# Longer background delays before the score matmuls of the product-key query stage and before the class-count matmuls of the list builder

A Trainium2 kernel in Tile, reviewed for correctness before it was run.

## The reference

~~~python
import math
import jax, jax.numpy as jnp
from jax import lax
import numpy as np
D_MODEL = 2048
BATCH = 1
SEQ = 256
DEPTH = 1
D_MIX = D_MODEL
GM_GROUPS = 8
GM_DIM = 128
GM_WIDTH = GM_GROUPS * GM_DIM
CHUNK = 128
NA_HEADS = 16
HEAD_DIM = 64
NA_WIDTH = NA_HEADS * HEAD_DIM
IN_WIDTH = 2 * GM_WIDTH + 3 * NA_WIDTH
GRID_W = 64
NA_ROWS = 8
NA_COLS = 16
N_KEYS = 128
N_EXPERTS = N_KEYS * N_KEYS
PEER_HEADS = 8
PEER_QDIM = 256
PEER_QHALF = PEER_QDIM // 2
PEER_TOPK = 16
PEER_CHUNK = 128
ALPHA = (2.0 * DEPTH) ** 0.25
BETA = (8.0 * DEPTH) ** -0.25
LN_EPS = 1e-5
kernel_name = "hymba_gmlp_natten_peer_deepnorm"
def _layernorm(x, g, b):
    xf = x.astype(jnp.float32)
    mu = jnp.mean(xf, axis=-1, keepdims=True)
    var = jnp.mean(jnp.square(xf - mu), axis=-1, keepdims=True)
    y = (xf - mu) * lax.rsqrt(var + LN_EPS)
    return (y * g.astype(jnp.float32) + b.astype(jnp.float32)).astype(x.dtype)
def _spatial_gating(u, v, v_g, v_b, w_s, b_s):
    B, S, _ = u.shape
    v = _layernorm(v, v_g, v_b)
    v = v.reshape(B, S // CHUNK, CHUNK, GM_GROUPS, GM_DIM)
    sv = jnp.einsum('gpq,bnqgc->bnpgc', w_s, v) + b_s.T[None, None, :, :, None]
    return u * sv.reshape(B, S, GM_WIDTH)
def _neighbourhood_attention(q, k, v, rpb):
    B, S = q.shape[0], q.shape[1]
    rows = S // GRID_W
    kr = min(NA_ROWS, rows)
    def to_grid(t):
        return t.reshape(B, rows, GRID_W, NA_HEADS, HEAD_DIM).transpose(0, 3, 1, 2, 4)
    qg, kg, vg = to_grid(q), to_grid(k), to_grid(v)
    col_start = np.clip(np.arange(GRID_W) - NA_COLS // 2, 0, GRID_W - NA_COLS)
    col_idx = col_start[:, None] + np.arange(NA_COLS)[None, :]
    col_off = col_idx - np.arange(GRID_W)[:, None] + (NA_COLS - 1)
    scale = HEAD_DIM ** -0.5
    def row_block(r):
        rs = jnp.clip(r - kr // 2, 0, rows - kr)
        q_r = lax.dynamic_index_in_dim(qg, r, axis=2, keepdims=False)
        k_w = lax.dynamic_slice_in_dim(kg, rs, kr, axis=2)[:, :, :, col_idx]
        v_w = lax.dynamic_slice_in_dim(vg, rs, kr, axis=2)[:, :, :, col_idx]
        row_off = rs + jnp.arange(kr) - r + (NA_ROWS - 1)
        bias = jnp.take(rpb, row_off, axis=1)[:, :, col_off]
        s = (jnp.einsum('bhcd,bhicjd->bhcij', q_r, k_w).astype(jnp.float32) * scale
             + bias.transpose(0, 2, 1, 3)[None].astype(jnp.float32))
        p = jax.nn.softmax(s.reshape(B, NA_HEADS, GRID_W, kr * NA_COLS), axis=-1)
        p = p.reshape(s.shape).astype(v.dtype)
        return jnp.einsum('bhcij,bhicjd->bhcd', p, v_w)
    out = lax.map(row_block, jnp.arange(rows))
    return out.transpose(1, 0, 3, 2, 4).reshape(B, S, NA_WIDTH)
def _peer(x, wq, subkeys, u_tab, v_tab):
    B, S, D = x.shape
    T = B * S
    xf = x.reshape(T, D)
    q = (xf @ wq).reshape(T, PEER_HEADS, 2, PEER_QHALF).astype(jnp.float32)
    s = jnp.einsum('thpk,hpnk->thpn', q, subkeys.astype(jnp.float32))
    top_s, top_i = lax.top_k(s, PEER_TOPK)
    cand_s = top_s[:, :, 0, :, None] + top_s[:, :, 1, None, :]
    cand_i = top_i[:, :, 0, :, None] * N_KEYS + top_i[:, :, 1, None, :]
    best_s, pos = lax.top_k(cand_s.reshape(T, PEER_HEADS, PEER_TOPK * PEER_TOPK), PEER_TOPK)
    idx = jnp.take_along_axis(cand_i.reshape(T, PEER_HEADS, PEER_TOPK * PEER_TOPK), pos, axis=-1)
    gate = jax.nn.softmax(best_s, axis=-1).astype(x.dtype)
    nb = T // PEER_CHUNK
    idx = idx.reshape(nb, PEER_CHUNK, PEER_HEADS * PEER_TOPK)
    gate = gate.reshape(nb, PEER_CHUNK, PEER_HEADS * PEER_TOPK)
    xc = xf.reshape(nb, PEER_CHUNK, D)
    def apply_experts(args):
        xb, ib, gb = args
        h = jnp.einsum('td,tkd->tk', xb, u_tab[ib])
        w = gb * jax.nn.gelu(h, approximate=False)
        return jnp.einsum('tk,tkd->td', w, v_tab[ib])
    y = lax.map(apply_experts, (xc, idx, gate))
    return y.reshape(B, S, D)
def setup_inputs(seed: int = 0) -> dict:
    key = jax.random.key(seed)
    ks = jax.random.split(key, 24)
    f32 = jnp.float32
    nrm = lambda k, shape, s: jax.random.normal(k, shape, f32) * s
    L = DEPTH
    x = jax.random.normal(ks[0], (BATCH, SEQ, D_MODEL), f32)
    w_in_gm_qk = nrm(ks[1], (L, D_MODEL, 2 * GM_WIDTH + 2 * NA_WIDTH), D_MODEL ** -0.5)
    w_in_val = nrm(ks[2], (L, D_MODEL, NA_WIDTH), BETA * D_MODEL ** -0.5)
    w_in = jnp.concatenate([w_in_gm_qk, w_in_val], axis=-1)
    b_in = nrm(ks[3], (L, IN_WIDTH), 0.01)
    v_norm_g = 1.0 + nrm(ks[4], (L, GM_WIDTH), 0.02)
    v_norm_b = nrm(ks[5], (L, GM_WIDTH), 0.01)
    w_spatial = nrm(ks[6], (L, GM_GROUPS, CHUNK, CHUNK), CHUNK ** -0.5)
    b_spatial = 1.0 + nrm(ks[7], (L, GM_GROUPS, CHUNK), 0.01)
    rpb = nrm(ks[8], (L, NA_HEADS, 2 * NA_ROWS - 1, 2 * NA_COLS - 1), 0.02)
    w_out = nrm(ks[9], (L, D_MIX, D_MODEL), BETA * D_MIX ** -0.5)
    b_out = nrm(ks[10], (L, D_MODEL), 0.01)
    ln1_g = 1.0 + nrm(ks[11], (L, D_MODEL), 0.02)
    ln1_b = nrm(ks[12], (L, D_MODEL), 0.01)
    peer_wq = nrm(ks[13], (L, D_MODEL, PEER_HEADS * PEER_QDIM), D_MODEL ** -0.5)
    peer_subkeys = nrm(ks[14], (L, PEER_HEADS, 2, N_KEYS, PEER_QHALF), PEER_QHALF ** -0.5)
    peer_u = nrm(ks[15], (L, N_EXPERTS, D_MODEL), D_MODEL ** -0.5)
    peer_v = nrm(ks[16], (L, N_EXPERTS, D_MODEL), BETA * PEER_HEADS ** -0.5)
    ln2_g = 1.0 + nrm(ks[17], (L, D_MODEL), 0.02)
    ln2_b = nrm(ks[18], (L, D_MODEL), 0.01)
    return {"x": x, "w_in": w_in, "b_in": b_in, "v_norm_g": v_norm_g, "v_norm_b": v_norm_b,
            "w_spatial": w_spatial, "b_spatial": b_spatial, "rpb": rpb,
            "w_out": w_out, "b_out": b_out, "ln1_g": ln1_g, "ln1_b": ln1_b,
            "peer_wq": peer_wq, "peer_subkeys": peer_subkeys, "peer_u": peer_u, "peer_v": peer_v,
            "ln2_g": ln2_g, "ln2_b": ln2_b}
def reference(x, w_in, b_in, v_norm_g, v_norm_b, w_spatial, b_spatial, rpb,
              w_out, b_out, ln1_g, ln1_b, peer_wq, peer_subkeys, peer_u, peer_v,
              ln2_g, ln2_b):
    B, S, _ = x.shape
    for l in range(DEPTH):
        h = x @ w_in[l] + b_in[l]
        gm = jax.nn.gelu(h[..., :2 * GM_WIDTH], approximate=False)
        u, v = gm[..., :GM_WIDTH], gm[..., GM_WIDTH:]
        a_out = _spatial_gating(u, v, v_norm_g[l], v_norm_b[l], w_spatial[l], b_spatial[l])
        qkv = h[..., 2 * GM_WIDTH:].reshape(B, S, 3, NA_HEADS, HEAD_DIM)
        b_out_na = _neighbourhood_attention(qkv[:, :, 0], qkv[:, :, 1], qkv[:, :, 2], rpb[l])
        mix = jnp.concatenate([a_out, b_out_na], axis=-1) @ w_out[l] + b_out[l]
        x = _layernorm(ALPHA * x + mix, ln1_g[l], ln1_b[l])
        ffn = _peer(x, peer_wq[l], peer_subkeys[l], peer_u[l], peer_v[l])
        x = _layernorm(ALPHA * x + ffn, ln2_g[l], ln2_b[l])
    return x
_first_inputs = setup_inputs
def setup_inputs(seed=0):
    import zlib
    import numpy as np
    out = dict(_first_inputs(seed))
    spreads = {}
    factors = {'b_in': 6.117,
     'v_norm_g': 7.808,
     'v_norm_b': 8.0,
     'b_spatial': 8.0,
     'rpb': 8.0,
     'b_out': 4.85,
     'ln1_b': 4.177,
     'ln2_g': 2.829,
     'ln2_b': 5.683}
    for name, (base, spread) in spreads.items():
        noise = np.random.default_rng([zlib.crc32(name.encode()), seed]).standard_normal(out[name].shape)
        drawn = base * np.exp(spread * noise) if base else spread * noise
        out[name] = __import__('jax').numpy.asarray(drawn.astype(out[name].dtype))
    for name, factor in factors.items():
        out[name] = (out[name] * factor).astype(out[name].dtype)
    return out
_narrow_inputs = setup_inputs
def setup_inputs(seed=0):
    out = dict(_narrow_inputs(seed))
    wider = {'v_norm_g': 3.86,
     'v_norm_b': 6.24,
     'b_spatial': 6.41,
     'rpb': 12.0,
     'b_out': 3.39,
     'ln2_g': 3.19,
     'ln2_b': 3.18}
    for name, times in wider.items():
        mean = out[name].mean()
        out[name] = (mean + times * (out[name] - mean)).astype(out[name].dtype)
    return out
_drawn_inputs = setup_inputs
def setup_inputs(seed=0):
    import zlib
    import numpy as np
    out = dict(_drawn_inputs(seed))
    spreads = {}
    factors = {}
    for name, (base, spread) in spreads.items():
        noise = np.random.default_rng([zlib.crc32(name.encode()), seed]).standard_normal(out[name].shape)
        drawn = base * np.exp(spread * noise) if base else spread * noise
        out[name] = __import__('jax').numpy.asarray(drawn.astype(out[name].dtype))
    for name, factor in factors.items():
        out[name] = (out[name] * factor).astype(out[name].dtype)
    return out
~~~

## The kernel before

This version passed the check below.

Parts that the change does not touch are left out, as marked.

~~~python
from contextlib import ExitStack
import numpy as np
import concourse.bass as bass
import concourse.tile as tile
from concourse import mybir
from concourse._compat import with_exitstack
F32 = mybir.dt.float32
F32R = mybir.dt.float32r
I32 = mybir.dt.int32
BF16 = mybir.dt.bfloat16
U32 = mybir.dt.uint32
AF = mybir.ActivationFunctionType
OP = mybir.AluOpType
AX = mybir.AxisListType
P = 128
T = 256
D = 2048
KD = D // P
GRP = 8
NH = 16
HD = 64
PH = 8
TK = 16
NKEY = 128
ALPHA = 2.0 ** 0.25
EPS = 1e-5
LOW = -3.0e38
RAW_BUFS = 5
LOOK = 3
MORE = 4
DENSE = 3
CAP = (49, 28, 28)
FIRST = (0, CAP[0], CAP[0] + CAP[1])
NB = sum(CAP)
VBUFS = 5
NONE = 128.0 * 200
LAST = 3
HEAD = 3
KEPT1 = 2
EARLY = 0
VEC_PER_UNIT = 0.64
# ... lines 42 to 46 left out
def tile_encoder_block(ctx: ExitStack, tc: tile.TileContext, a, out):
    nc = tc.nc
    vec, act, pool, pe = nc.vector, nc.scalar, nc.gpsimd, nc.tensor
    const = ctx.enter_context(tc.tile_pool(name="const", bufs=1))
    xsp = ctx.enter_context(tc.tile_pool(name="xsp", bufs=1))
    rawp = ctx.enter_context(tc.tile_pool(name="rawp", bufs=RAW_BUFS))
    hlp = ctx.enter_context(tc.tile_pool(name="hlp", bufs=LOOK + 1))
    dram = ctx.enter_context(tc.tile_pool(name="dram", bufs=1, space=bass.MemoryType.DRAM))
    psp = ctx.enter_context(tc.tile_pool(name="psp", bufs=1, space=bass.MemoryType.PSUM))
    ctx.enter_context(tc.manual_schedule())
    def bank(i):
        return psp.tile([P, 512], F32, name=f"bank{i}", tag=f"bank{i}")
    def const_tile(shape, name, dt=F32):
        return const.tile(shape, dt, name=name, tag=name)
# ... lines 61 to 80 left out
    def emit_load():
# ... lines 82 to 84 left out
        raws[r] = [rawp.tile([P, 1024], F32, name="raw", tag="raw"), 2]
# ... lines 86 to 91 left out
    def emit_split():
# ... lines 93 to 100 left out
        if units[n].dest:
            H, L = units[n].dest()
        else:
# ... lines 104 to 107 left out
            H = p.tile([P, 512], F32R, name="H", tag="H")
            L = p.tile([P, 512], F32R, name="L", tag="L")
# ... lines 110 to 148 left out
    def run_units(upto):
        while state["mm"] < upto:
# ... lines 151 to 162 left out
            H, L = HL.pop(n)
# ... lines 164 to 172 left out
    def new_x():
        xs["X"] = xsp.tile([P, KD, 2, T], F32R, name="xHL", tag="xHL")
# ... lines 175 to 202 left out
    prem = pre_stack.enter_context(tc.tile_pool(name="prem", bufs=1))
    mixH = prem.tile([P, KD, T], F32R, name="mixH")
    mixL = prem.tile([P, KD, T], F32R, name="mixL")
    res = prem.tile([P, 2, D], F32, name="res")
    q_stack = ExitStack()
    preq = q_stack.enter_context(tc.tile_pool(name="preq", bufs=1))
    qT = preq.tile([P, GRP, T], F32, name="qT")
    kT = preq.tile([P, GRP, T], F32, name="kT")
    val = preq.tile([P, 2, 1024], F32, name="val")
    vg = preq.tile([P, 2, 1024], F32, name="vg")
    uT = preq.tile([P, GRP, T], F32, name="uT")
    wsT = preq.tile([P, GRP, P], F32, name="wsT")
    bsb = preq.tile([P, GRP, P], F32, name="bsb")
    vng = preq.tile([P, 1024], F32, name="vng")
    vnb = preq.tile([P, 1024], F32, name="vnb")
# ... lines 218 to 223 left out
    def halves(ps, then):
        t = const.tile([P, T], F32, name="half", tag="w", bufs=3)
# ... lines 226 to 234 left out
    def k_finish(b):
        def f(ps):
            halves(ps, lambda p, t: vec.scalar_tensor_tensor(kT[:, b, :], p, binT[:, 8 + b:9 + b], t,
                                                             op0=OP.add, op1=OP.add))
            if b == 0:
                add_bg("att1", pause(4))
            for h in range(2):
                add_bg("att%d" % h, attention(h, 2 * b + h))
# ... lines 243 to 249 left out
    def moving_units(cg, dest, after):
# ... lines 251 to 257 left out
        for k in range(KD):
            def pre(k=k):
                if k == 0:
                    st[0], st[1] = next_bank(), next_bank()
                    st["b"] = preq.tile([P, 512], F32, name="brow", tag="brow", bufs=1)
                    nc.sync.dma_start(st["b"], row_bcast(a["b_row"][cg], 512))
            us.append(Unit(
                moving_unit(lambda tb, k=k: xs["H"][:, k, tb * P:(tb + 1) * P],
                            lambda tb, k=k: xs["L"][:, k, tb * P:(tb + 1) * P],
                            lambda tb: st[tb], k == 0, k == KD - 1),
                pre=pre, post=fin if k == KD - 1 else None))
        return us
    def ln_scale(st, n):
        mv = const.tile([P, 2], F32, name="mv", tag="mv", bufs=2)
        vec.bn_aggr(mv, st[:, :n, :])
        sd = const.tile([P, 1], F32, name="sd", tag="sd", bufs=2)
        act.activation(sd, mv[:, 1:2], AF.Sqrt, bias=epst, scale=1.0)
        rs = const.tile([P, 1], F32, name="rs", tag="rs", bufs=2)
        vec.reciprocal(rs, sd)
        return mv, rs
    att_stack = ExitStack()
    attp = att_stack.enter_context(tc.tile_pool(name="attp", bufs=2))
    biases = {}
    def load_bias(h):
        if h < NH and h not in biases:
            t = attp.tile([P, 2, T], F32, name="abias", tag="abias", bufs=3)
            nc.sync.dma_start(t, a["bias"][h])
            biases[h] = t
    def attention(lane, h):
        j, o = h // 2, HD * (h % 2)
        sb, tb_ = (3, 4) if lane == 0 else (5, 6)
        load_bias(h)
        bt = biases[h]
        sc = bank(sb)
        for qb in range(2):
            pe.matmul(sc[:, qb * T:(qb + 1) * T], lhsT=qT[o:o + HD, j, qb * P:(qb + 1) * P],
                      rhs=kT[o:o + HD, j, :], start=True, stop=True)
        yield
        s2 = attp.tile([P, 2, T], F32, name="s2", tag="s2")
        mx = attp.tile([P, 2], F32, name="mx", tag="mx")
        sm = attp.tile([P, 2], F32, name="sm", tag="sm")
        for qb in range(2):
            vec.tensor_tensor_reduce(out=s2[:, qb, :], in0=sc[:, qb * T:(qb + 1) * T], in1=bt[:, qb, :],
                                     scale=1.0, scalar=LOW, op0=OP.add, op1=OP.max, accum_out=mx[:, qb:qb + 1])
        nm = attp.tile([P, 2], F32, name="nm", tag="nm")
        vec.tensor_scalar(nm, mx, -1.0, None, op0=OP.mult)
        load_bias(h + 2)
        yield
        for qb in range(2):
            act.activation(s2[:, qb, :], s2[:, qb, :], AF.Exp, bias=nm[:, qb:qb + 1], scale=1.0,
                           accum_out=sm[:, qb:qb + 1])
        yield
        rc = attp.tile([P, 2], F32, name="rc", tag="rc")
        vec.reciprocal(rc, sm)
        for qb in range(2):
            vec.tensor_scalar(s2[:, qb, :], s2[:, qb, :], rc[:, qb:qb + 1], None, op0=OP.mult)
        yield
        tp = bank(tb_)
        for qb in range(2):
            for kb in range(2):
                pe.transpose(tp[:, kb * T + qb * P:kb * T + (qb + 1) * P], s2[:, qb, kb * P:(kb + 1) * P], ident)
        yield
        pT = attp.tile([P, 2, T], F32, name="pT", tag="pT")
        act.activation(pT.rearrange("p k q -> p (k q)"), tp, AF.Copy)
        yield
        pv = bank(tb_)
        for kb in range(2):
            pe.matmul(pv[o:o + HD, :T], lhsT=val[:, kb, h * HD:(h + 1) * HD], rhs=pT[:, kb, :],
                      start=kb == 0, stop=kb == 1)
        yield
        act.activation(mixH[o:o + HD, GRP + j, :], pv[o:o + HD, :T], AF.Copy)
        yield
        vec.tensor_tensor(mixL[o:o + HD, GRP + j, :], pv[o:o + HD, :T],
                          mixH[o:o + HD, GRP + j, :].bitcast(F32), op=OP.subtract)
    def pause(n):
        for _ in range(n):
            yield
    def v_norm():
        for tb in range(2):
            act.activation(vg[:, tb, :], vg[:, tb, :], AF.Gelu)
        yield
        yield
        mr = []
        for tb in range(2):
            st = const.tile([P, 2, 6], F32, name="bst", tag="bst", bufs=2)
            for c in range(2):
                vec.bn_stats(st[:, c, :], vg[:, tb, c * 512:(c + 1) * 512])
                yield
            mr.append(ln_scale(st, 2))
        for tb in range(2):
            mv, rs = mr[tb]
            for c in range(2):
                s = slice(c * 512, (c + 1) * 512)
                vec.scalar_tensor_tensor(vg[:, tb, s], vg[:, tb, s], mv[:, 0:1], vng[:, s],
                                         op0=OP.subtract, op1=OP.mult)
                yield
                vec.scalar_tensor_tensor(vg[:, tb, s], vg[:, tb, s], rs, vnb[:, s], op0=OP.mult, op1=OP.add)
                yield
        yield from pause(12)
        for g in range(GRP):
            yield from spatial(g)
    def spatial(g):
        ps = bank(5 + g % 2)
        for n in range(2):
            pe.matmul(ps[:, n * P:(n + 1) * P], lhsT=vg[:, n, g * P:(g + 1) * P], rhs=wsT[:, g, :],
                      start=True, stop=True)
        yield
        sv = attp.tile([P, 2, P], F32, name="sv", tag="sv")
        vec.tensor_tensor(sv, ps[:, :T].rearrange("p (n q) -> p n q", n=2),
                          bsb[:, None, g, :].to_broadcast([P, 2, P]), op=OP.add)
        mx = attp.tile([P, T], F32, name="mixraw", tag="mixraw")
        vec.tensor_tensor(mx, sv.rearrange("p n q -> p (n q)"), uT[:, g, :], op=OP.mult)
        yield
        act.activation(mixH[:, g, :], mx, AF.Copy)
        yield
        vec.tensor_tensor(mixL[:, g, :], mx, mixH[:, g, :].bitcast(F32), op=OP.subtract)
        yield
    mixps = {}
    def wout_units(dcs, held=0):
        us = []
        for k in range(KD):
            keep = k >= KD - held
            for dc in dcs:
                def pre(k=k, dc=dc):
                    if k == 0:
                        for tb in range(2):
                            mixps[tb, dc] = bank((0, 1, 2, 7, 3, 4, 5, 6)[dc * 2 + tb])
                def mm(H, L, k=k, dc=dc, keep=keep):
                    def part(tbs):
                        moving_unit(lambda tb: mixH[:, k, tb * P:(tb + 1) * P],
                                    lambda tb: mixL[:, k, tb * P:(tb + 1) * P],
                                    lambda tb: mixps[tb, dc], k == 0, k == KD - 1, tbs)(H, L)
                    if keep:
                        part((0,))
                        fin["rest1"].append(lambda: part((1,)))
                    else:
                        part((0, 1))
                us.append(Unit(
                    mm, pre=pre,
                    dest=(lambda k=k: [lnp.tile([P, 512], F32R, name="%s%d" % (q, k)) for q in ("wH", "wL")]) if keep else None,
                    post=(lambda dc=dc: add_bg("mix", mix_done(dc))) if k == KD - 1 and not held else None))
        return us
    def mix_done(dc, tbs=(0, 1)):
        for tb in tbs:
            s = res[:, tb, dc * 512:(dc + 1) * 512]
            vec.tensor_tensor(s, mixps[tb, dc], s, op=OP.add)
            yield
            vec.bn_stats(x1st[tb][:, dc, :], s)
            yield
    x1st = {}
    scores = {}
    top = {}
    got = {}
    seen = {}
    def wq_finish(b):
        def f(ps):
            qs = topp.tile([P, T], F32, name="qs", tag="qs", bufs=2)
            halves(ps, lambda p, t: vec.tensor_tensor(qs, p, t, op=OP.add))
            def later():
                yield
                sp = bank(6)
                for tb in range(2):
                    pe.matmul(sp[:, tb * P:(tb + 1) * P], lhsT=qs[:, tb * P:(tb + 1) * P], rhs=subT[:, b, :],
                              start=True, stop=True)
                yield
                act.activation(scores["s"][:, :, b, :], sp[:, :T].rearrange("p (t n) -> p t n", t=2), AF.Copy)
                if b % 2 == 1:
                    for tb in range(2):
                        add_bg("topk", topk(tb, b // 2))
                yield
            add_bg("score", later())
        return f
    def count_seen(tb, h, c, A, B):
        yield from pause(5)
        for k in range(PH):
            pe.matmul(seen[tb][:, :NKEY], lhsT=A[:, k, :], rhs=B[:, k, :], start=h == 0 and c == 0 and k == 0,
                      stop=h == PH - 1 and c == 1 and k == PH - 1)
        got["seen"] = got.get("seen", 0) + 1
        yield
    def topk(tb, h):
        def tile_(shape, name, dt=F32):
            return topp.tile(shape, dt, name=name, tag="%s%d" % (name, tb), bufs=1)
        tv, ti, tif = tile_([P, 2, TK], "tv"), tile_([P, 2, TK], "ti", U32), tile_([P, 2, TK], "tif")
        for p in range(2):
            s = scores["s"][:, tb, 2 * h + p, :]
            s2 = tile_([P, NKEY], "s2k")
            vec.max(tv[:, p, 0:8], s)
            vec.max_index(ti[:, p, 0:8], tv[:, p, 0:8], s)
            vec.match_replace(out=s2, in_to_replace=tv[:, p, 0:8], in_values=s, imm_value=LOW)
            yield 0.7
            vec.max(tv[:, p, 8:16], s2)
            vec.max_index(ti[:, p, 8:16], tv[:, p, 8:16], s2)
            yield 0.5
        vec.tensor_copy(tif, ti)
        cand, cand2 = tile_([P, TK, TK], "cand"), tile_([P, TK * TK], "cand2")
        vec.tensor_tensor(cand, tv[:, 0, :, None].to_broadcast([P, TK, TK]),
                          tv[:, 1, None, :].to_broadcast([P, TK, TK]), op=OP.add)
        yield 0.45
        cf = cand.rearrange("p a b -> p (a b)")
        best = top["best"][:, tb, h, :]
        pos = tile_([P, TK], "pos", U32)
        vec.max(best[:, 0:8], cf)
        vec.max_index(pos[:, 0:8], best[:, 0:8], cf)
        yield 0.7
        vec.match_replace(out=cand2, in_to_replace=best[:, 0:8], in_values=cf, imm_value=LOW)
        vec.max(best[:, 8:16], cand2)
        yield 0.7
        vec.max_index(pos[:, 8:16], best[:, 8:16], cand2)
        pp = tile_([P, 2, TK], "pp", U32)
        vec.tensor_scalar(pp[:, 0, :], pos, 4, None, op0=OP.logical_shift_right)
        vec.tensor_scalar(pp[:, 1, :], pos, 15, None, op0=OP.bitwise_and)
        pf = tile_([P, 2, TK], "pf")
        vec.tensor_copy(pf, pp)
        yield 0.65
        for p in range(2):
            oh = cand if p == 0 else cand2.rearrange("p (a b) -> p a b", b=TK)
            vec.tensor_tensor(oh, pf[:, p, :, None].to_broadcast([P, TK, TK]),
                              iota[:, None, 0:TK].to_broadcast([P, TK, TK]), op=OP.is_equal)
            vec.tensor_tensor(oh, oh, tif[:, p, None, :].to_broadcast([P, TK, TK]), op=OP.mult)
            yield 0.7
            vec.tensor_reduce(top["i%d" % p][:, tb, h, :], oh, axis=AX.X, op=OP.add)
            yield 0.35
        if tb not in seen:
            seen[tb] = bank((2, 7)[tb])
        for c in range(2):
            s = slice(c * PH, (c + 1) * PH)
            A, B = [topp.tile([P, PH, NKEY], BF16, name="hot%d" % p, tag="hot%d" % p, bufs=4) for p in range(2)]
            for p, o in enumerate((A, B)):
                vec.tensor_tensor(o, iota[:, None, :].to_broadcast([P, PH, NKEY]),
                                  top["i%d" % p][:, tb, h, s, None].to_broadcast([P, PH, NKEY]), op=OP.is_equal)
                yield 1.1
            add_bg("seen", count_seen(tb, h, c, A, B))
            yield
        got[h] = got.get(h, 0) + 1
        if got[h] == 2:
            add_bg("gate", gate_head(h))
    tab = [dram.tile([NKEY * P + 1, 2 * P], F32, name="tab%d" % tb) for tb in range(2)]
    gate, put, hput = {}, {}, {0: [], 1: []}
    def after(i, js):
        for j in js:
            tc.add_manual_dep(i, j.name, mybir.DependencyInfo(mybir.DependencyClass.Sync, mybir.DependencyReason.DATA),
                              reason="the table's order")
    def apart(tb, i):
        tc.declare_no_dep(i, group="tab%d" % tb, reason="places that differ")
        tc.add_to_no_dep_group("tab%d" % tb, i)
        return i
    def zero_table():
        z = preq.tile([P, T], F32, name="zero", tag="zero")
        pool.memset(z, 0.0)
        for tb in range(2):
            nc.sync.dma_start(tab[tb][0:1, :], z[0:1, :])
        for c in range(16):
            for tb in range(2):
                yield from pause(4)
                nc.sync.dma_start(tab[tb][1 + c * 1024:1 + (c + 1) * 1024, 0:P].rearrange("(p r) t -> p r t", r=8),
                                  z[:, None, 0:P].to_broadcast([P, 8, P]))
    def gate_head(h):
        b = top["best"][:, :, h, :]
        e = topp.tile([P, 2, TK], F32, name="ge", tag="ge", bufs=2)
        vec.tensor_tensor(e, b, b[:, :, 0:1].to_broadcast([P, 2, TK]), op=OP.subtract)
        act.activation(e, e, AF.Exp)
        pl = topp.tile([P, 2, TK], F32, name="pl", tag="pl", bufs=2)
        for tb in range(2):
            vec.tensor_scalar(pl[:, tb], top["i0"][:, tb, h, :], float(2 * P), tcol, op0=OP.mult, op1=OP.add)
        vec.scalar_tensor_tensor(gate["i"][:, :, h, :], top["i1"][:, :, h, :], float(2 * P * P), pl, op0=OP.mult, op1=OP.add)
        yield
        sm = topp.tile([P, 2], F32, name="gs", tag="gs", bufs=2)
        vec.tensor_reduce(sm, e, axis=AX.X, op=OP.add)
        vec.reciprocal(sm, sm)
        vec.tensor_tensor(gate["g"][:, :, h, :], e, sm[:, :, None].to_broadcast([P, 2, TK]), op=OP.mult)
        yield
        now = {0: [], 1: []}
        for k in range(TK):
            for tb in range(2):
                i = apart(tb, pool.indirect_dma_start(
                    out=tab[tb].rearrange("e (t o) -> (e t) o", o=1),
                    out_offset=bass.IndirectOffsetOnAxis(ap=gate["i"][:, tb, h, k:k + 1], axis=0),
                    in_=gate["g"][:, tb, h, k:k + 1], in_offset=None, compute_op=OP.add).ins)
                now[tb].append(i)
        for tb in range(2):
            after(now[tb][0], put.get(tb, []))
            put[tb] = now[tb]
        top["done"] = top.get("done", 0) + 1
    def u_finish_block(b):
        def f(ps):
            held = {}
            def add(p, t):
                vec.tensor_tensor(t, p, t, op=OP.add)
                held["t"] = t
            halves(ps, add)
            def gelu():
                s = upp.tile([P, T], F32, name="hs", tag="hs", bufs=3)
                act.activation(s, held["t"], AF.Gelu)
                for tb in range(2):
                    hput[tb].append(apart(tb, nc.scalar.dma_start(tab[tb][1 + b * P:1 + (b + 1) * P, P:],
                                                                  s[:, tb * P:(tb + 1) * P]).ins))
                if b == NKEY - 1:
                    more_tabs()
            posts.append(gelu)
        return f
    lists = {}
    def make_lists():
        f = lp.tile([P, 2, NKEY], F32, name="f")
        for tb in range(2):
            vec.tensor_scalar(f[:, tb, :], seen[tb][:, :NKEY], 0.0, None, op0=OP.is_gt)
        vec.memset(f[:, :, :DENSE], 0.0)
        cls = lp.tile([P, 3, NKEY], BF16, name="cls")
        vec.tensor_tensor(cls[:, 0, :], f[:, 0, :], f[:, 1, :], op=OP.mult)
        for j in range(2):
            vec.tensor_tensor(cls[:, 1 + j, :], f[:, j, :], cls[:, 0, :], op=OP.subtract)
        yield 1.4
        yield
        sums = bank(2)
        for k in range(3):
            pe.matmul(sums[:, k * P:(k + 1) * P], lhsT=cls[:, k, :], rhs=ones, start=True, stop=True)
        yield
        tot = lp.tile([P, 3, P], BF16, name="tot")
        act.activation(tot.rearrange("p k b -> p (k b)"), sums[:, :3 * P], AF.Copy)
        yield
        yield
        place, count = bank(3), bank(7)
        for k in range(3):
            s = slice(k * P, (k + 1) * P)
            pe.matmul(place[:, s], lhsT=less, rhs=cls[:, k, :], start=True, stop=False)
            pe.matmul(place[:, s], lhsT=tot[:, k, :], rhs=less, start=False, stop=True)
        for k in range(3):
            pe.matmul(count[:, 16 * k:16 * k + 16], lhsT=tot[:, k, :], rhs=ones[:, :16], start=True, stop=True)
        yield
        w = [lp.tile([P, NKEY], F32, name="w%d" % k) for k in range(3)]
        for k in range(3):
            vec.scalar_tensor_tensor(w[k], place[:, k * P:(k + 1) * P], 128.0 * FIRST[k] - NONE, cls[:, k, :],
                                     op0=OP.add, op1=OP.mult)
        yield 0.9
        vec.tensor_tensor(w[0], w[0], w[1], op=OP.add)
        vec.scalar_tensor_tensor(w[0], w[0], NONE, w[2], op0=OP.add, op1=OP.add)
        wi, ws = [lp.tile([P, NKEY], I32, name="wi%d" % k) for k in range(2)], w[1:]
        vec.tensor_copy(wi[0], w[0])
        yield 0.7
        vec.tensor_scalar(wi[1], wi[0], 127, None, op0=OP.bitwise_and)
        vec.tensor_copy(ws[1], wi[1])
        vec.tensor_scalar(wi[0], wi[0], 7, None, op0=OP.logical_shift_right)
        vec.tensor_copy(ws[0], wi[0])
        yield 0.8
        over = lp.tile([P, 3], F32, name="over")
        for k in range(3):
            vec.tensor_scalar(over[:, k:k + 1], count[:, 16 * k:16 * k + 1], 128.0 * CAP[k], None, op0=OP.is_gt)
        om = lp.tile([P, 1], F32, name="om")
        vec.tensor_reduce(om, over, axis=AX.X, op=OP.max)
        vec.tensor_copy(lists["over"], om)
        yield 0.6
        col, row = ws
        L = bank(6)
        hot = {}
        def one_hot(b):
            A = lp.tile([P, P], BF16, name="hotA", tag="hotA", bufs=10)
            B = lp.tile([P, 2, NB], BF16, name="hotB", tag="hotB", bufs=10)
            vec.tensor_scalar(A, iota, row[:, b:b + 1], None, op0=OP.is_equal)
            vec.tensor_scalar(B[:, 0, :], iota[:, :NB], col[:, b:b + 1], rank, op0=OP.is_equal, op1=OP.mult)
            vec.tensor_scalar(B[:, 1, :], iota[:, :NB], col[:, b:b + 1], float(b), op0=OP.is_equal, op1=OP.mult)
            hot[b] = A, B
        for i in range(DENSE, NKEY + 8):
            if i < NKEY:
                one_hot(i)
            b = i - 8
            if b >= DENSE:
                A, B = hot.pop(b)
                pe.matmul(L[:, :2 * NB], lhsT=A, rhs=B.rearrange("p j c -> p (j c)"), start=b == DENSE, stop=b == NKEY - 1)
            yield 0.9
        la = lp.tile([P, NB], F32, name="la")
        act.activation(la, L[:, :NB], AF.Copy)
        yield
        lf = lp.tile([P, NB], F32, name="lf")
        vec.scalar_tensor_tensor(lf, L[:, NB:2 * NB], 128.0, la, op0=OP.mult, op1=OP.add)
        vec.tensor_scalar(lf, lf, float(NKEY * P), None, op0=OP.min)
        vec.tensor_copy(lists["tab"], lf)
        vec.tensor_scalar(lists["val"], lf, -1.0, 0.0, op0=OP.add, op1=OP.max)
        lists["ready"] = True
    def order():
        both, one, two = [[(h, FIRST[k] + c) for c in range(CAP[k])] for k, h in enumerate(((0, 1), (0,), (1,)))]
        seq = [((0, 1), -1 - b) for b in range(DENSE)]
        one = [x for y in zip(one, two) for x in y]
        m = len(both) - LAST
        for i in range(m):
            seq.append(both[i])
            seq += one[len(one) * i // m:len(one) * (i + 1) // m]
        return seq + both[m:]
    SEQ = order()
    vst = dict(load=0, tab=0, w=0)
    tabs, W, yps = {}, {}, {}
    def column(n, which):
        c = SEQ[n][1]
        return bass.IndirectOffsetOnAxis(ap=lists[which][:, c:c + 1], axis=0)
    def emit_values():
        n = vst["load"]
        if n >= len(SEQ):
            return
        vst["load"] += 1
        t = vp.tile([P, D], F32, name="vraw", tag="vraw", bufs=VBUFS)
        vraws[n] = [t, 4]
        b = -1 - SEQ[n][1]
        if b >= 0:
            nc.sync.dma_start(t, a["pv"][b * P:(b + 1) * P, :])
        else:
            pool.indirect_dma_start(out=t, out_offset=None, in_=a["pv"], in_offset=column(n, "val"))
    def emit_tab():
        n = vst["tab"]
        vst["tab"] += 1
        t = tabs[n] = vp.tile([P, 2, 2 * P], F32, name="tb", tag="tb", bufs=4)
        b = -1 - SEQ[n][1]
        for tb in SEQ[n][0]:
            if b >= 0:
                after(nc.sync.dma_start(t[:, tb, :], tab[tb][1 + b * P:1 + (b + 1) * P, :]).ins, put[tb] + [hput[tb][b]])
            else:
                assert len(hput[tb]) == NKEY
                i = pool.indirect_dma_start(out=t[:, tb, :], out_offset=None, in_=tab[tb], in_offset=column(n, "tab")).ins
                if n == DENSE:
                    after(i, put[tb] + hput[tb])
    def more_tabs():
        while vst["tab"] < min(vst["w"] + 3, len(SEQ)) and (SEQ[vst["tab"]][1] < 0 or len(hput[1]) == NKEY):
            emit_tab()
    def w_steps(n):
        hs = SEQ[n][0]
        s = slice(hs[0], hs[-1] + 1)
        def product():
            t = tabs[n]
            vec.tensor_tensor(t[:, s, P:], t[:, s, :P], t[:, s, P:], op=OP.mult)
        def high():
            W[n] = vp.tile([P, 2, 2, P], F32R, name="w", tag="wv", bufs=4)
            act.activation(W[n][:, 0, s, :], tabs[n][:, s, P:], AF.Copy)
        def low():
            vec.tensor_tensor(W[n][:, 1, s, :], tabs.pop(n)[:, s, P:], W[n][:, 0, s, :].bitcast(F32), op=OP.subtract)
            vst["w"] = n + 1
            more_tabs()
        return product, high, low
    def v_units():
        us = []
        places = [(n, dc) for n in range(len(SEQ) - LAST) for dc in range(4)]
        places += [(n, dc) for dc in range(4) for n in range(len(SEQ) - LAST, len(SEQ))]
        seen = set()
        todo = [[] for _ in places]
        def kept(i):
            if i < RAW_BUFS:
                t = rawp.tile([P, 1024], F32R, name="raw", tag="raw")
                return t[:, :512], t[:, 512:]
            return [endp.tile([P, 512], F32R, name="%s%d" % (q, i)) for q in "HL"]
        for n, dc in places:
            hs = SEQ[n][0]
            def pre(n=n, dc=dc):
                if n == 0:
                    for tb in range(2):
                        yps[tb, dc] = bank((4, 5, 6, 7, 2, 3, 0, 1)[dc * 2 + tb])
            def mm(H, L, n=n, dc=dc, hs=hs):
                def part(tb):
                    w = W[n]
                    moving_unit(lambda tb: w[:, 0, tb, :], lambda tb: w[:, 1, tb, :],
                                lambda tb: yps[tb, dc], n == 0, n == len(SEQ) - 1, (tb,))(H, L)
                part(hs[0])
                if n >= len(SEQ) - LAST:
                    fin["rest"].append((n, dc, lambda: part(1)))
                elif hs == (0, 1):
                    part(1)
            u = Unit(mm, pre=pre, dest=(lambda i=len(us) - len(places) + 4 * LAST: kept(i)) if n >= len(SEQ) - LAST else None,
                     post=(lambda dc=dc: fin["y"](dc)) if n == len(SEQ) - 1 else None)
            u.src = (1, n, dc)
# ... lines 722 to 758 left out
    for i, u in enumerate(us[:EARLY]):
        u.dest = lambda i=i: [lnp.tile([P, 512], F32R, name="%s%d" % (q, i)) for q in ("qH", "qL")]
# ... lines 761 to 770 left out
    dif = preq.tile([P, P], I32, name="dif", tag="dif")
# ... lines 772 to 785 left out
    def prepare():
        yield from pause(10)
        nc.sync.dma_start(vng, row_bcast(a["vn_g"], 1024))
        yield from pause(6)
        nc.sync.dma_start(vnb, row_bcast(a["vn_b"], 1024))
        yield from pause(6)
        nc.sync.dma_start(wsT, a["w_sT"])
        yield from pause(6)
        nc.sync.dma_start(bsb.rearrange("p g q -> p (g q)"), row_bcast(a["b_s"], GRP * P))
        yield from pause(12)
        for tb in range(2):
            nc.sync.dma_start(res[:, tb, :], a["x"][tb * P:(tb + 1) * P, :])
            yield from pause(6)
        for h in range(2):
            load_bias(h)
        for c in range(4):
            s = slice(c * 512, (c + 1) * 512)
            br = preq.tile([P, 512], F32, name="brow2", tag="brow2", bufs=1)
            nc.sync.dma_start(br, row_bcast(a["b_out"][s], 512))
            yield from pause(5)
            for tb in range(2):
                vec.scalar_tensor_tensor(res[:, tb, s], res[:, tb, s], ALPHA, br, op0=OP.mult, op1=OP.add)
# ... lines 808 to 811 left out
    for tb in range(2):
        x1st[tb] = const.tile([P, 4, 6], F32, name="x1st%d" % tb, tag="x1st%d" % tb)
# ... lines 814 to 818 left out
    lnp = lnp_stack.enter_context(tc.tile_pool(name="lnp", bufs=1))
    run_units(n_w1 - 4)
    warm = const.tile([P, 1], F32, name="warm", tag="warm")
# ... lines 822 to 826 left out
    x1d = dram.tile([P, 2, D], F32, name="x1d")
# ... lines 828 to 830 left out
    nm = const.tile([P, 1], F32, name="nm1", tag="nm1")
# ... lines 832 to 843 left out
    def ln1_split(c):
        x1 = lnp.tile([P, 4, T], F32, name="x1", tag="x1", bufs=2)
# ... lines 846 to 874 left out
    upp = up_stack.enter_context(tc.tile_pool(name="upp", bufs=1))
    more.update(p=up_stack.enter_context(tc.tile_pool(name="more", bufs=MORE)), n=0)
    gate["g"] = upp.tile([P, 2, PH, TK], F32, name="gate_g")
    gate["i"] = upp.tile([P, 2, PH, TK], U32, name="gate_i")
    for n, dt in (("tab", U32), ("val", U32)):
        lists[n] = upp.tile([P, NB], dt, name="list_" + n)
    lists["over"] = upp.tile([P, 1], I32, name="list_over")
    top_stack = ExitStack()
    topp = top_stack.enter_context(tc.tile_pool(name="topp", bufs=1))
    scores["s"] = topp.tile([P, 2, 16, NKEY], F32, name="scores")
    subT = topp.tile([P, 16, NKEY], F32, name="subT")
    pool.dma_start(subT, a["subT"])
    for n in ("best", "i0", "i1"):
        top[n] = topp.tile([P, 2, PH, TK], F32, name="top_" + n)
# ... lines 889 to 893 left out
    vp = vp_stack.enter_context(tc.tile_pool(name="vp", bufs=1))
    lp_stack = ExitStack()
    lp = lp_stack.enter_context(tc.tile_pool(name="lp", bufs=1))
# ... lines 897 to 904 left out
    y_st = {tb: const.tile([P, 4, 6], F32, name="yst%d" % tb, tag="x1st%d" % tb) for tb in range(2)}
# ... lines 906 to 912 left out
    def ln2(tb, spread):
# ... lines 914 to 916 left out
        nm = const.tile([P, 1], F32, name="nm2", tag="nm2", bufs=2)
# ... lines 918 to 930 left out
    def residual():
        yield from pause(24)
        for c in range(4):
            s = slice(c * 512, (c + 1) * 512)
            for j, n in enumerate(("ln1_g", "ln1_b")):
                pool.dma_start(gb1[:, j, s], row_bcast(a[n][s], 512))
                yield from pause(5)
            for tb in range(2):
                pool.dma_start(x1b[:, tb, s], x1d[:, tb, s])
                yield from pause(5)
        for tb in range(2):
            for c in range(4):
                s = slice(c * 512, (c + 1) * 512)
                for j, op in enumerate((OP.mult, OP.add)):
                    yield from pause(11)
                    vec.tensor_tensor(x1b[:, tb, s], x1b[:, tb, s], gb1[:, j, s], op=op)
        ys["y"] = gb1
        for c in range(4):
            s = slice(c * 512, (c + 1) * 512)
            for q in "gb":
                pool.dma_start(ys[q][:, s], row_bcast(a["ln2_" + q][s], 512))
                yield from pause(5)
    def y_ready(dc):
        add_bg("y", y_done(dc, 0))
# ... lines 955 to 957 left out
    endp = end_stack.enter_context(tc.tile_pool(name="endp", bufs=1))
    ends = xsp.tile([P, 2, 2, D], F32, name="yx", tag="xHL")
    gb1, x1b = ends[:, 0], ends[:, 1]
    ys["g"], ys["b"] = [endp.tile([P, D], F32, name=n) for n in ("g2r", "b2r")]
# ... lines 962 to 979 left out
    with tc.If(flag > 0):
        y = ys["y"]
        vec.memset(y, 0.0)
        with tc.For_i(0, NKEY, 1) as i:
            t = vp.tile([P, D], F32, name="vraw", tag="vraw", bufs=VBUFS)
            nc.sync.dma_start(t, a["pv"].rearrange("(b p) d -> b p d", p=P)[bass.ds(i, 1)].rearrange("a p d -> p (a d)"))
            g = vp.tile([P, 2, 2 * P], F32, name="tb", tag="tb", bufs=4)
# ... lines 987 to 989 left out
            w = vp.tile([P, 2, 2, P], F32R, name="w", tag="wv", bufs=4)
# ... lines 991 to 993 left out
            for dc in range(4):
                s = slice(dc * 512, (dc + 1) * 512)
                H = hlp.tile([P, 512], F32R, name="H", tag="H")
                L = hlp.tile([P, 512], F32R, name="L", tag="L")
# ... lines 998 to 1062 left out
def kernel(**inputs):
    import concourse.bacc as bacc
    from concourse.bass_utils import run_bass_kernel_spmd
    arrays = _layout({k: np.asarray(v) for k, v in inputs.items()})
    nc = bacc.Bacc("TRN2", target_bir_lowering=False, num_devices=1)
    a = {n: nc.dram_tensor("in_" + n, v.shape, mybir.dt.from_np(v.dtype), kind="ExternalInput").ap()
         for n, v in arrays.items()}
    out = nc.dram_tensor("out_y", (T, D), F32, kind="ExternalOutput").ap()
# ... lines 1071 to 1075 left out
~~~

## The change

The change keeps TensorE from waiting on VectorE for small background matmuls placed between the large weight units. The product-key score matmuls now come four background steps after the query block is assembled. The class-count matmuls in `make_lists` come six steps after `cls` is computed, where they had two before (the score matmuls had one). The arithmetic, tiles and banks stay the same, so the operands should be ready when TensorE reaches these instructions.

~~~diff
--- before.py
+++ after.py
@@ -413,9 +413,9 @@
         def f(ps):
             qs = topp.tile([P, T], F32, name="qs", tag="qs", bufs=2)
             halves(ps, lambda p, t: vec.tensor_tensor(qs, p, t, op=OP.add))
             def later():
-                yield
+                yield from pause(4)
                 sp = bank(6)
                 for tb in range(2):
                     pe.matmul(sp[:, tb * P:(tb + 1) * P], lhsT=qs[:, tb * P:(tb + 1) * P], rhs=subT[:, b, :],
                               start=True, stop=True)
@@ -565,9 +565,9 @@
         vec.tensor_tensor(cls[:, 0, :], f[:, 0, :], f[:, 1, :], op=OP.mult)
         for j in range(2):
             vec.tensor_tensor(cls[:, 1 + j, :], f[:, j, :], cls[:, 0, :], op=OP.subtract)
         yield 1.4
-        yield
+        yield from pause(5)
         sums = bank(2)
         for k in range(3):
             pe.matmul(sums[:, k * P:(k + 1) * P], lhsT=cls[:, k, :], rhs=ones, start=True, stop=True)
         yield
~~~

## The check

The check is the build for the chip, then a run in the instruction-level simulator with its race detector on. The run must end, and the outputs must be finite and agree with the reference within bounds. The ways it can end:

A. it passes
B. a data race: two accesses to the same memory (SBUF, PSUM or DRAM) that nothing orders, a PSUM bank conflict among them
C. a semaphore race: a wait that different increments can meet, or an increment or clear that is not ordered with a wait and can change what the wait sees
D. deadlock or hang: instructions wait on each other for ever, whether the build finds the cycle, the simulator stops, or the run times out
E. NaN or inf turns up in an output or on the way
F. wrong values: finite, but they differ from the reference by more than the check allows
G. a read of memory that was never written or still holds another tile's data, or an access out of bounds
H. the build refuses the kernel: no space, an operand or instruction that the hardware rules do not allow, or a check of the builder such as low-precision accumulation
I. the chip stops the program with an error

## The review, before the run

No formula, shape, dtype or index changes. The program runs under `tc.manual_schedule()`, so moving a matmul in the background stream changes each engine's order and the lifetime of what the matmul reads.

**How background work advances.** The stepping code is not shown, but its use shows the shape. `add_bg("att1", pause(4))` is queued ahead of the attention generators to offset lane 1, which only makes sense if a named lane is a FIFO. `attention` uses fixed banks per lane and `attp` has two buffers for two lanes, which also implies one live generator per lane. The pause lengths in `zero_table`, `prepare` and `residual` fit one step per weight unit.

**Score lane, the risky place.** `later()` goes into lane "score" once per query block.
- Supply: a block has 16 contraction chunks of 128 columns, and a unit holds 512 columns (`H`, `L` are `[P, 512]`). That is 4 units per block, so 64 units for 16 blocks.
- Service before: three yields, or four resumptions counting the end. This fits in 4 units, so the lane kept pace.
- Service after: 4 + 1 + 1 = 6 yields, or seven resumptions. The lane falls behind by at least 2 steps per block.

**Buffer at stake.** `qs = topp.tile([P, T], F32, name="qs", tag="qs", bufs=2)` is written at once by `halves` in `wq_finish`. It is read only by the delayed matmul `lhsT=qs[:, tb * P:(tb + 1) * P]`. The write of block b+2 needs the slot of block b, so it must wait for block b's matmuls.

Count the block-0 finish as step 0:
- `qs(b+2)` is written near step 4b + 2, since the first `HEAD` = 3 blocks are interleaved.
- The matmul on `qs(b)` is emitted near step 6b + 5.
- The matmul lags by about 2b + 2: 2 steps at b = 0, 6 at b = 2, and 28 at b = 13.

A one-step lag can resolve, because `LOOK = 3` units are already split. A lag of five or more cannot. VectorE stops at the write of a new `qs`. The low-part splits behind it in VectorE's order never run, and `hlp` holds only `LOOK + 1` = 4 pairs. TensorE runs out of `H`/`L` before it reaches the score matmul that would free the slot. VectorE then waits for TensorE and TensorE for VectorE, around the sixth or seventh block. Tile should find this slot cycle at build. If lanes stepped every generator at once, the matmul at +5 would precede the reuse at +8 from block 2 on and the change would likely be safe.

**Checked and found safe**
- Bank 6: `sp` is written by the matmuls, then drained by the `AF.Copy` one step later. The lane is serial, so one bank is enough.
- `scores["s"]`: `topk` is queued after the copy of the odd block is emitted. The top-k lane needs about 18 units per call, so a later start barely moves it.
- `count_seen` already has `pause(5)`. Two per top-k call and four `hot` buffers still cover it.
- `make_lists`: `f` reads `seen` before `sums = bank(2)` and `count = bank(7)` reuse those banks. `f` and `cls` are allocated once, so `pause(5)` cannot overrun a ring.
- The list builder finishes about four units later. `lists["ready"]` must precede the gathered loads, and the hidden driver probably waits for it. This is a smaller risk.
- Accumulation flags are unchanged. The score and class-sum matmuls are single start/stop groups on distinct columns.
- Numerics are identical if the program completes.

The place that deserves the least trust is the two-buffer `qs` ring against the longer `later()` in a FIFO lane.

Chances: A 0.19, B 0.01, C 0.01, D 0.68, E 0.01, F 0.01, G 0.04, H 0.04, I 0.01.

Forecast: D.

## The result

The version deadlocked.

~~~text
DeadlockException: Deadlock detected!
Tile qs_4146 (needed by I-4149, InstTensorTensor from kernel.py::415) is waiting for a slot of tag 'qs' (without tag= or offset=, a tile's tag is its name) of pool 'topp' (bufs=2); all of that tag's slots are held by qs_4019, qs_4076.
Tile raw_4172 (needed by I-4173, InstDMACopy from kernel.py::87) is waiting for a slot of tag 'raw' (without tag= or offset=, a tile's tag is its name) of pool 'rawp' (bufs=5); all of that tag's slots are held by raw_4008, raw_4039, raw_4065, raw_4100, raw_4135.
Tile bank5_4279 (needed by I-4280, InstMatmult from kernel.py::189) is waiting for a slot of tag 'bank5' (without tag= or offset=, a tile's tag is its name) of pool 'psp' (bufs=1); all of that tag's slots are held by bank5_4067.
Tile H_4297 (needed by I-4299, InstActivation from kernel.py::112) is waiting for a slot of tag 'H' (without tag= or offset=, a tile's tag is its name) of pool 'more' (bufs=4); all of that tag's slots are held by H_4154, H_4168, H_4189, H_4205.
If the tiles on a line above must be live at the same time, raise bufs= for their tag or give some of them another tag.
  line 1071, in kernel: with tile.TileContext(nc) as tc:
~~~

## The repair

A later version passed the same check. Against the failing version:

~~~diff
--- before.py
+++ after.py
@@ -405,33 +405,33 @@
             vec.bn_stats(x1st[tb][:, dc, :], s)
             yield
     x1st = {}
     scores = {}
     top = {}
     got = {}
     seen = {}
     def wq_finish(b):
         def f(ps):
-            qs = topp.tile([P, T], F32, name="qs", tag="qs", bufs=2)
+            qs = topp.tile([P, T], F32, name="qs", tag="qs", bufs=5)
             halves(ps, lambda p, t: vec.tensor_tensor(qs, p, t, op=OP.add))
             def later():
                 yield from pause(4)
                 sp = bank(6)
                 for tb in range(2):
                     pe.matmul(sp[:, tb * P:(tb + 1) * P], lhsT=qs[:, tb * P:(tb + 1) * P], rhs=subT[:, b, :],
                               start=True, stop=True)
                 yield
                 act.activation(scores["s"][:, :, b, :], sp[:, :T].rearrange("p (t n) -> p t n", t=2), AF.Copy)
                 if b % 2 == 1:
                     for tb in range(2):
                         add_bg("topk", topk(tb, b // 2))
                 yield
-            add_bg("score", later())
+            add_bg("score%d" % (b % 3), later())
         return f
     def count_seen(tb, h, c, A, B):
         yield from pause(5)
         for k in range(PH):
             pe.matmul(seen[tb][:, :NKEY], lhsT=A[:, k, :], rhs=B[:, k, :], start=h == 0 and c == 0 and k == 0,
                       stop=h == PH - 1 and c == 1 and k == PH - 1)
         got["seen"] = got.get("seen", 0) + 1
         yield
     def topk(tb, h):
~~~

## Which parts matter

Each of these was run through the same check:

- only the part of the repair at lines 414 to 414 (from `qs = topp.tile([P, T], F32, name="qs", tag="qs", bufs=2)`) of the failing version: deadlocked, as before
- only the part of the repair at lines 428 to 428 (from `add_bg("score", later())`) of the failing version: passed the check

## Why

**The lines at fault.** `later()` now opens with `yield from pause(4)` and still joins one lane, `add_bg("score", later())`. Its matmul, `lhsT=qs[:, tb * P:(tb + 1) * P]`, is the last reader of a `qs` tile. That tile comes from a ring of two: `qs = topp.tile([P, T], F32, name="qs", tag="qs", bufs=2)`.

**Arithmetic.** A query block has 16 chunks of 128 columns at 512 columns per unit. After the first three blocks, which are interleaved, it therefore supplies one `later()` every four units. Before the change a `later()` had three yields, four resumptions with its end, so a lane stepped once per unit kept pace. After the change it has six yields, seven resumptions. In a FIFO lane the backlog then grows by about two steps per block. The lane driver is left out, so FIFO stepping and the exact rate are inferred.

The resumption at the end likely shares its step with the next `later()`, so each takes six steps: counting the block-0 finish as step 0, the matmul on `qs(b)` falls near step 6b + 4 and the write of `qs(b+2)` near 4b + 2, as the first three blocks are interleaved. The gap is 2b + 2 and keeps growing.

**Order of events.** Under `manual_schedule()` each engine is taken to run in code order. The numbers in the message appear to follow code order:
- `qs_4019` and `qs_4076` are written, and both are still held.
- I-4149, from line 415, is the VectorE add that writes `qs_4146`. It needs a third slot.
- I-4280 is a TensorE matmul that waits for `bank5`.
- The score matmul that would free `qs_4019` has not run. If TensorE is stopped at I-4280, that matmul stands after I-4280.

VectorE thus stops at I-4149, waiting for a matmul that is later in TensorE's order. TensorE stops at I-4280, because `bank5_4067` is still held. By its number that bank probably collects the block that I-4149 reads, which would make I-4149 the instruction that frees it. That closes the cycle. The low-part splits behind I-4149, if they run on VectorE (the code is left out), cannot run either; they and the stopped matmuls would keep the `H` tiles held, and ScalarE stops at I-4299. The load I-4173 stops for a `raw` slot. These two lines of the message are consequences.

**The repair.** `add_bg("score%d" % (b % 3), later())` alone passed. After the first three blocks each lane now receives a `later()` every twelve units against seven resumptions, so no backlog forms. From block 2 on the matmul on `qs(b)` is emitted about four steps after its block finishes, ahead of the reuse about eight steps after it; at block 0 it comes about two steps behind the reuse, which still passed, and two buffers suffice. This removes the cause. Bank 6 stays safe: `sp` lives about one step, and the next block opens it one step later in the first three blocks, behind the copy of the lane before, and four steps later after that.

`bufs=5` alone deadlocked. Three more slots postpone the wait, but too little for sixteen blocks while the lag still grows: the gap becomes 2b − 10, which reaches 10 at the last reuse, b = 10. It is spare room in the full repair. The `pause(5)` in `make_lists` stays in the passing version and has no part in the fault.

**Not settled.** The evidence does not show the trip that failed, how large a lag the pipeline tolerates, or the message of the `bufs=5` run. With six steps per block its gap would reach 10. Two lanes would give eight units against seven resumptions; not run.

## On a chip

The build stops here, so no program reaches the chip. If the same order were emitted with waits it would probably hang, since VectorE's queue is strict FIFO and matmuls keep program order (the Trainium skill, "TensorE: Matmul & The Clock Gate"), and an unsatisfiable set of waits is a listed cause of hangs ("Debugging Trainium Hangs"); not run.

## The review in hindsight

The forecast was right. The deciding step compared supply with service: four units per block against "6 yields, or seven resumptions". That step also put the fault in the two-buffer `qs` ring, which the message names first.

Some details were loose. The review counted seven resumptions and then used 6b + 5. At six steps, with the first three blocks interleaved, a ring of five would lag by up to 10, which fits the deadlock of the `bufs=5` run.

It also said "`hlp` holds only `LOOK + 1` = 4 pairs" and concluded that "A lag of five or more cannot" resolve. The message shows `H` tiles in pool `more`. The printed line `more.update(p=up_stack.enter_context(tc.tile_pool(name="more", bufs=MORE)), n=0)` opens that pool before `topp`, so the tolerance was probably undercounted, and "around the sixth or seventh block" rested on it.

The review had TensorE starving for `H`/`L`. The message instead lists TensorE waiting for a slot of `bank5`, a link the review did not name.

## What to carry to other kernels

When a delay is added to work queued in a serial background lane, compare the steps each item now takes with the interval at which items arrive. If service is slower than arrival, the lag grows with every trip, and a larger ring helps only if it covers the lag that the last item reaches, less what the look-ahead tolerates: here five buffers still failed. Splitting the items over enough lanes to restore the rate passed with the original two buffers.
